# A change to a kernel

A Trainium2 kernel in raw Bass. Each change is traced through the code before it is run; then its result is given, and at the end why.

## The inputs

From the reference program:

~~~python
D_MODEL = 1024
BATCH = 1
SEQ = 256
DEPTH = 1
ATTN_HEADS = 6
ATTN_HEAD_DIM = 64
ATTN_WIDTH = ATTN_HEADS * ATTN_HEAD_DIM
MOBA_BLOCK = 256
MOBA_TOPK = 3
MOBA_QUERY_CHUNK = 64
SSD_HEADS = 6
SSD_HEAD_DIM = 64
SSD_WIDTH = SSD_HEADS * SSD_HEAD_DIM
SSD_GROUPS = 2
SSD_STATE = 128
SSD_CONV = 4
SSD_CHUNK = 128
XBC_WIDTH = SSD_WIDTH + 2 * SSD_GROUPS * SSD_STATE
POOL_WINDOWS = (2, 4, 8, 16)
POOL_GROUPS = len(POOL_WINDOWS)
POOL_GROUP_DIM = 64
POOL_WIDTH = POOL_GROUPS * POOL_GROUP_DIM
MIX_WIDTH = ATTN_WIDTH + SSD_WIDTH + POOL_WIDTH
IN_PROJ_WIDTH = 3 * ATTN_WIDTH + SSD_WIDTH + XBC_WIDTH + SSD_HEADS + POOL_WIDTH
FFN_HIDDEN = ((8 * D_MODEL // 3 + 255) // 256) * 256
NORM_EPS = 1e-6
NEG_INF = -1e30
CTX_LEN = 256
GRID_W = 64
N_HEADS = 8
HEAD_DIM = 64
D_ATTN = N_HEADS * 2 * HEAD_DIM
D_HYENA = D_MODEL
SHORT_CONV = 3
FILTER_EMB = 33
FILTER_ORDER = 64
DECAY_TARGET = 1e-2
FAST_DECAY_PCT = 0.3
SLOW_DECAY_PCT = 1.5
D_FF = 2816
ROPE_THETA = 10000.0
def setup_inputs(seed=0):
    out = dict(first_inputs(seed))
    for name, value in second_inputs(seed + 1).items():
        if name != "x":
            out[name + "_2"] = value
    return out
def setup_inputs(seed=0):
    import zlib
    import numpy as np
    out = dict(_drawn_inputs(seed))
    spreads = {}
    factors = {'conv_b': 3.688,
     'b_ada_2': 3.528,
     'norm_g_2': 4.758,
     'hy_conv_b_2': 8.0,
     'filt_b1_2': 6.502,
     'filt_b2_2': 5.885,
     'filt_b3_2': 4.794,
     'filt_freq_2': 8.0,
     'lambda_k1_2': 8.0,
     'subln_g_2': 8.0}
    for name, (base, spread) in spreads.items():
        noise = np.random.default_rng([zlib.crc32(name.encode()), seed]).standard_normal(out[name].shape)
        drawn = base * np.exp(spread * noise) if base else spread * noise
        out[name] = jnp.asarray(drawn.astype(out[name].dtype))
    for name, factor in factors.items():
        out[name] = (out[name] * factor).astype(out[name].dtype)
    return out
~~~

## The kernel

This version passes the check below. Parts that the changes do not touch are left out, as marked.

~~~python
from contextlib import ExitStack
import numpy as np
import concourse.bass as bass
from concourse import mybir
F32 = mybir.dt.float32
F32R = mybir.dt.float32r
ALU = mybir.AluOpType
ACT = mybir.ActivationFunctionType
AX = mybir.AxisListType
P = 128
D = 1024
KD = D // P
T = 256
FH = 2816
KH = FH // P
RAW = 5
HL = 3
BANKS = 4
# ... lines 19 to 21 left out
NT1 = 3
# ... lines 23 to 43 left out
def constants():
# ... lines 45 to 62 left out
    axis, half, i = p // 32 % 2, p // 16 % 2, p % 16
# ... lines 64 to 90 left out
    return dict(consts=c, rcount=rcount, rope=rope, dft=dft, filt_z=zt, decay=np.ascontiguousarray(decay))
# ... lines 92 to 96 left out
TURNED_IN = (2, 7)
TURNS = {
    "sq": dict(mix1=8, ffn1=4, pre2c=8, pre2x=8, post2=16, rows2=8, rows3=4),
# ... lines 100 to 109 stand in the diff
SQ1, PART1, ROOT1, INV1 = 96, 100, 102, 104
SQX, SQG, PARTX, ROOTX, INVX, TMPX = 106, 110, 114, 118, 122, 126
SQY, SQR, PARTY, ROOTY, INVY = 128, 136, 144, 152, 192
# ... lines 113 to 115 left out
PARTS2 = ((0, 0), (0, 1), (0, 2), (0, 3), (1, 0), (1, 1), (1, 2), (1, 3))
PAIRS2X, PAIRS2C = ((0, 1), (4, 1), (2, 4), (3, 4)), ((0, 1), (2, 1), (4, 1), (6, 1))
VALUES_IN = (5, 4, 5)
# ... lines 119 to 124 stand in the diff
SPECTRA_BANKS, BY_SCALAR = (5, 6, 1, 3, 5, 6, 1, 3), (4, 5)
SPECTRUM_AT = (10, 12, 14, 16)
GATE_AT = (0, 1, 4, 5, 2, 3, 6, 7)
# ... lines 128 to 130 left out
def since(kind, m):
    turns = list(TURNS[kind])
    return sum(TURNS[kind][t] for t in turns[:turns.index(m)])
class Slab:
    def __init__(self, name, j, src, at, kt, cols, k0, first, last, bank, oc):
        self.name, self.j, self.src, self.at, self.kt, self.cols = name, j, src, at, kt, cols
        self.k0, self.first, self.last, self.bank, self.oc = k0, first, last, bank, oc
# ... lines 138 to 154 left out
def plan():
    st = {"in1": stage_slabs("in1", N_IN1 - 1, banks=(0, 1))}
    for x in st["in1"]:
        x.j += 1
        x.bank = IN_BANKS[x.j]
# ... lines 160 to 162 left out
    st["up1"] = stage_slabs("up1", 2 * KH)
    st["down1"] = row_slabs_of("down1", KH)
    st["up2"] = stage_slabs("up2", 2 * KH, cols=2 * T)
    st["down2"] = half_slabs_of("down2", KH // 2)
    st["q2"] = stage_slabs("q2", banks=(0, 2))
    st["hy_x1"] = stage_slabs("hy_x1", banks=(1, 3))
    st["k2"] = stage_slabs("k2", cols=2 * T)
    st["v2"] = stage_slabs("v2", cols=2 * T)
    for name in WOVEN[:-1]:
        st[name] = stage_slabs(name, banks=(0, 1))
    for name in ("hy_out", "da_out"):
# ... lines 174 to 179 stand in the diff
        work += st[name]
    st["mixed"] = [x for pair in zip(st["q2"], st["hy_x1"]) for x in pair]
    work += st["mixed"]
    for name in ("k2", "v2") + WOVEN + ("da_out", "o2", "up3", "down3"):
        work += st[name]
    rides = {}
    for n in range(12):
        rides["up1", 3 * n + 5] = [n]
# ... lines 188 to 213 left out
def build(nc, d, out):
    st, work, ring = plan()
    with ExitStack() as ctx:
        def keep(name, shape, dt=F32):
            return ctx.enter_context(nc.sbuf_tensor(name, shape, dt))
        def place(at, name, shape, dt=F32):
            with ExitStack() as held:
                if at:
                    held.enter_context(nc.sbuf_tensor(f"below_{name}", [P, at // 4], F32))
                return held.enter_context(nc.sbuf_tensor(name, shape, dt))
        names = {}
        def sem(name):
            if name not in names:
                names[name] = ctx.enter_context(nc.semaphore(name))
            return names[name]
        KB = 1024
# ... lines 230 to 243 left out
        rinv = keep("rinv", [P, T])
        rtmp = keep("rtmp", [P, T])
        raw = keep("raw", [P, RAW, D])
        hi = keep("hi", [P, HL, D], F32R)
        lo = keep("lo", [P, HL, D], F32R)
        hsd = place(0, "hsd", [P, 2, 2 * D])
        spec_im = place(0, "spec_im", [P, KD, 2 * T])
        nl = keep("nl", [P, KD, 2 * T], F32R)
        proj = place(0, "proj", [P, KD, 2 * T])
        ygx = place(0, "ygx", [P, 2, D])
        nh = keep("nh", [P, KD, 2 * T], F32R)
        x_, c_ = slice(0, T), slice(T, 2 * T)
# ... lines 256 to 279 left out
        H = place(0, "H", [P, 2, KH, 2, T], F32R)
        sg = place(88 * KB, "sg", [P, 2, 2 * T])
# ... lines 282 to 314 left out
        pT2 = [place(at * KB, f"pT2_{n}", [P, 4, P]) for n, at in enumerate((90, 104))]
        dft = place(92 * KB, "dft_s", [P, 16, P])
        cvt = place(100 * KB, "cvt", [P, 4, T])
# ... lines 318 to 323 stand in the diff
        xgr = place(0, "xgr", [P, 2, D])
        squares = place(100 * KB, "squares", [P, 2, 512])
        diag = place(105 * KB, "diag", [P, 2, P])
# ... lines 327 to 340 left out
        ps = ctx.enter_context(nc.psum_tensor("ps", [P, 8, 512], F32))
# ... lines 342 to 349 left out
        hi_done, lo_done, slab_used = sem("hi_done"), sem("lo_done"), sem("slab_used")
        ada_used = sem("ada_used")
        bank_free = [sem(f"bank_free{b}") for b in range(BANKS)]
        block = ctx.enter_context(nc.Block())
# ... lines 354 to 364 stand in the diff
            return mod[:, 8 * q + k, s:s + 1]
        def gain_of(m, k):
            row = ["pre2x", "pre2c", "post2x", "post2c", "mod2x", "mod2c", "post_mix2", "pre3",
# ... lines 368 to 370 left out
        def _(sp):
            def load_x(half):
                w = slice(4 * half, 4 * half + 4)
# ... lines 374 to 390 left out
            for b, (tt, at, n) in enumerate(OUT_PARTS[:-1]):
                w = slice(at, at + n)
                sp.wait_ge(sem("x"), since("x", "rows3") + b + 1)
# ... lines 394 to 396 left out
        def _(pool):
# ... lines 398 to 400 left out
            def step(ins):
                nonlocal n
                n += 1
                ins.then_inc(sem("pool_step"), 1)
                pool.wait_ge(sem("pool_step"), n)
# ... lines 406 to 412 left out
            pool.wait_ge(slab_used, 2)
            pool.dma_start(cvec[:, :, :], d["cvec"]).then_inc(sem("c_landed"), 16)
            pool.wait_ge(sem("nh"), since("nh", "mix1") + KD)
            pool.wait_ge(sem("nl"), since("nl", "mix1") + KD)
# ... lines 417 to 444 left out
                    .then_inc(sem("xg_pool"), 1)
# ... lines 446 to 448 left out
            pool.wait_ge(sem("nl"), since("nl", "ffn1") + TURNS["nl"]["ffn1"])
# ... lines 450 to 486 left out
            pool.wait_ge(sem("hl_done"), 2 * KH)
# ... lines 488 to 498 left out
            pool.wait_ge(slab_used, st["down2"][-1].s + 1)
            pool.dma_start(rope[:, :, :], d["rope"]).then_inc(sem("rope_landed"), 16)
            pool.wait_ge(sem("gain_rows_landed"), 96)
            pool.wait_ge(slab_used, st["k2"][0].s + 1)
            pool.wait_ge(sem("kf_copied"), 6)
            pool.wait_ge(sem("kf_moved"), 2)
            pool.wait_ge(bank_free[3], st["down2"][-1].uses[3] + 1)
# ... lines 506 to 513 left out
            for x in st["hy_v"]:
                pool.wait_ge(bank_free[x.bank], x.use + 1)
                pool.tensor_tensor(u[:, x.j, :], u[:, x.j, :], cvt[:, x.j % 4, :], ALU.mult)\
                    .then_inc(sem("u_ready"), 1)
            for g in range(4):
# ... lines 519 to 526 left out
                if ft:
                    pool.wait_ge(sem("re_summed"), g + 1)
                    pool.wait_ge(sem("yf_ready"), g + 1)
                    for m, y in enumerate((proj, spec_im)):
# ... lines 531 to 533 left out
                        pool.tensor_tensor(high, low, high, ALU.subtract).then_inc(sem("folded"), 1)
            pool.wait_ge(sem("o2_ready"), 2 * HEADS2)
            pool.dma_start(gain_rows[:, :, :].rearrange("p n d -> p (n d)"),
                           gain_flat[3 * D:6 * D].unsqueeze(0).broadcast_to([P, 3 * D]))\
                .then_inc(sem("gain_rows_landed"), 16)
            pool.wait_ge(sem("gain_rows_landed"), 112)
            for b in range(2):
                w = slice(b * 512, b * 512 + 512)
# ... lines 542 to 547 stand in the diff
            def split(s):
                if s >= len(work):
                    return
                x = work[s]
                r, h, n = x.g % RAW, s % HL, x.kt * P
                act.wait_ge(raw_landed[r], 16 * (x.g // RAW) + 16)
                if s >= HL:
                    act.wait_ge(slab_used, s - HL + 1)
                act.activation(hi[:, h, 0:n], raw[:, r, 0:n], ACT.Copy).then_inc(hi_done, 1)
            def prime(n, func):
                act.activation(idle[:, n:n + 1], cc("one"), func)
            def got(x):
# ... lines 560 to 566 stand in the diff
                                   bias=0.0 if x.name == "up1" else small[:, SHIFT3 + q % 2:SHIFT3 + q % 2 + 1])\
                       .then_inc(sem("gate_open"), 1)
                elif x.j % 2 == 0:
                    if not q:
                        split(x.s + HL)
                    act.wait_ge(slab_used, x.s + 1)
                    if q >= 2:
                        act.wait_ge(sem("hl_done"), base + q - 1)
                    act.activation(sg[:, q % 2, 0:x.cols], got(x), ACT.Silu)\
                       .then_inc(bank_free[x.bank], 1)
                    if q:
                        split(x.s + HL)
                else:
                    split(x.s + HL)
                    act.wait_ge(bank_free[x.bank], x.use + 1)
                    act.activation(hidden(x, q, 0), gate_tile(x, q), ACT.Copy).then_inc(sem("hh_done"), 1)
            def feed(name):
# ... lines 584 to 589 stand in the diff
            def row_square(m, n, col, src, to=None):
                if n >= (2 if to is None else 1):
                    act.wait_ge(sem("sq"), since("sq", m) + n - (1 if to is None else 0))
                act.activation(squares[:, n % 2, :] if to is None else to, src, ACT.Square,
                               accum_out=small[:, col:col + 1]).then_inc(sem("sq"), 1)
            def row_root(m, n, parts, squared, col, part, to):
                act.wait_ge(sem("acc"), since("acc", m) + parts)
                act.wait_ge(sem("sq"), since("sq", m) + squared)
                act.activation(small[:, to:to + 1], small[:, col:col + 1], ACT.Sqrt,
                               scale=1.0 / D, bias=small[:, part:part + 1]).then_inc(sem("root"), 1)
            def bank_done(x, b, done):
                if b < 3:
                    act.wait_ge(sem("rows_done"), done + b + 1)
                else:
                    act.wait_ge(slab_used, x.s + 1)
            def pieces_rounded(m, between):
                if m == "pre3":
                    act.wait_ge(slab_used, st["o2"][-1].s + 1)
                    act.activation(nh[:, :, T:T + 2], mod[:, 6 * KD:7 * KD, 0:1].broadcast_to([P, KD, 2]), ACT.Copy)\
                       .then_inc(sem("nh"), 1)
# ... lines 610 to 613 left out
                       .then_inc(sem("nh"), 1)
# ... lines 615 to 618 left out
            def root(m, to=None, src=None, bias="eps"):
                act.wait_ge(sem("stat"), since("stat", m) + TURNS["stat"][m])
                act.activation(rtmp[:, :] if to is None else to, ps[:, STAT, 0:T] if src is None else src,
                               ACT.Sqrt, scale=1.0 / D, bias=cc(bias)).then_inc(sem("root"), 1)
# ... lines 623 to 625 left out
            for k in range(KD):
# ... lines 627 to 629 left out
                   .then_inc(sem("nh"), 1)
                if k == 3:
# ... lines 632 to 634 left out
                    act.activation(hi[:, 0, 0:512], raw[:, 0, 0:512], ACT.Copy).then_inc(sem("hi_half"), 1)
                    act.activation(hi[:, 0, 512:D], raw[:, 0, 512:D], ACT.Copy).then_inc(hi_done, 1)
# ... lines 637 to 643 left out
            def exps(t):
                for qt, (a, b) in enumerate(((0, 128), (128, 384))):
                    act.wait_ge(sem("nmax_ready"), 2 * t + qt + 1)
                    for h in range(2):
                        o = 4 * t + 2 * qt + h
                        act.activation(prob[:, t % 2, h, a:b], prob[:, t % 2, h, a:b], ACT.Exp,
                                       bias=small[:, 2 + o:3 + o], accum_out=small[:, 14 + o:15 + o])\
# ... lines 651 to 656 left out
            def turned(t):
                act.wait_ge(sem("pt_ready"), t + 1)
                act.activation(pT[:, t % 2, :, :], ps[:, 6:8, 0:384], ACT.Copy).then_inc(sem("pt_copied"), 1)
            def mixed_heads(t):
                act.wait_ge(sem("o1_ready"), t + 1)
                act.activation(nh[:, t, c_], ps[:, STAT, 0:T], ACT.Copy).then_inc(sem("o1_hi"), 1)
            for x in st["in1"]:
# ... lines 664 to 674 left out
                if p == 2:
# ... lines 676 to 682 left out
                    act.activation(dtA[0:6, 3, :], dtA[0:6, 3, :], ACT.Ln, bias=cc("one")[0:6, :])\
                       .then_inc(sem("dt_step"), 1)
                if 1 <= p <= 7:
                    j = p - 1
# ... lines 687 to 693 stand in the diff
                if p == 7:
                    act.wait_ge(sem("dte_arg"), 1)
                    act.activation(small[:, 64:70], small[:, 64:70], ACT.Exp).then_inc(sem("dte_ready"), 1)
# ... lines 697 to 701 left out
                if p == 9:
                    act.wait_ge(sem("conv1_done"), 7)
                    for w in (slice(0, NT1), slice(NT1, 7)):
                        act.activation(cT[:, w, :], cT[:, w, :], ACT.Silu).then_inc(sem("cT_ready"), 1)
# ... lines 706 to 710 left out
                if p == 11:
                    act.wait_ge(sem("ssd_made"), 2)
                    act.activation(btok[:, :, :], ps[:, STAT, 0:256].rearrange("p (g n) -> p g n", g=2),
                                   ACT.Copy).then_inc(sem("btok_copied"), 1)
                    act.wait_ge(sem("seg_ready"), 12)
                    act.activation(seg[:, :, :], seg[:, :, :], ACT.Exp).then_inc(sem("decay1_ready"), 1)
                if p == 13:
                    act.wait_ge(sem("ssd_made"), 4)
                    act.activation(prev[:, :], ps[:, 5, 0:384], ACT.Copy).then_inc(sem("prev_copied"), 1)
# ... lines 720 to 731 left out
                if p == 17:
                    act.wait_ge(sem("ystat_ready"), 1)
                    act.activation(yroot[:, :, :], streams(ps[:, 5, :]), ACT.Sqrt, scale=1.0 / 192,
                                   bias=cc("eps")).then_inc(sem("root_ready"), 1)
# ... lines 736 to 740 left out
                if p == 18:
                    for t in range(3):
                        act.wait_ge(sem("ymix_ready"), t + 1)
                        act.activation(nh[:, 3 + t, c_], yssd[:, t, :], ACT.Copy).then_inc(sem("ymix_hi"), 1)
# ... lines 745 to 810 left out
                    act.wait_ge(sem("xg_pool"), 2 + b + 1)
# ... lines 812 to 828 left out
            for k in range(KD):
                act.wait_ge(sem("piece_made"), since("piece_made", "pre2x") + k // 2 + 1)
                act.activation(nh[:, k, x_], ps[:, 4 + k // 2, k % 2 * T:k % 2 * T + T], ACT.Identity,
                               bias=shift_of("pre2x", k)).then_inc(sem("nh"), 1)
# ... lines 833 to 835 left out
                act.wait_ge(sem("rinv"), since("rinv", "pre2x") + 3 + b // 2)
# ... lines 837 to 852 left out
                act.wait_ge(sem("rinv"), since("rinv", "post2") + NORMS2.index((1, tt)) + 1)
# ... lines 854 to 856 left out
            def operand_pair(m, n, pairs, bank, cols):
                k0, gap = pairs[n]
                act.wait_ge(sem("piece_made"), since("piece_made", m) + n + 1)
                for j in range(2):
                    k = k0 + gap * j
                    act.activation(xv[:, k, :], ps[:, bank, j * T:j * T + T], ACT.Identity, scale=gain_of(m, k),
                                   bias=shift_of(m, k)).then_inc(sem("xg"), 1)
                act.wait_ge(sem("xg"), since("xg", m) + 2 * n + 2)
                act.activation(nh[:, k0:k0 + gap + 1:gap, cols], xv[:, k0:k0 + gap + 1:gap, :], ACT.Copy)\
                   .then_inc(sem("nh"), 1)
# ... lines 867 to 934 left out
                   .then_inc(sem("conv_mid"), 1)
# ... lines 936 to 987 left out
            for name in WOVEN:
                for x in st[name]:
# ... lines 990 to 1026 left out
                    if p == 34:
                        act.wait_ge(sem("oss_ready"), 2 * HEADS2)
                        act.activation(small[:, 208:224], small[:, 192:208], ACT.Sqrt, scale=1.0 / P,
                                       bias=cc("eps")).then_inc(sem("root_ready"), 1)
# ... lines 1031 to 1074 left out
            act.wait_ge(sem("x"), since("x", "rows3") + len(OUT_PARTS))
            act.dma_start(out[:, tt, at:at + n], xtok[:, tt, at:at + n]).then_inc(sem("out_landed"), 16)
        @block.vector
        def _(dve):
            n = 0
            def step(ins):
                nonlocal n
                n += 1
                ins.then_inc(sem("dve_step"), 1)
                return n
            def after(k):
                dve.wait_ge(sem("dve_step"), k)
# ... lines 1087 to 1099 left out
            def split(s):
                if s >= len(work):
                    return
                x = work[s]
                for m, g in x.chunks:
                    modulation(m, g)
                r, h, w = x.g % RAW, s % HL, x.kt * P
                dve.wait_ge(hi_done, s + 1)
                dve.tensor_tensor(lo[:, h, 0:w], raw[:, r, 0:w], hi[:, h, 0:w].bitcast(F32),
                                  ALU.subtract).then_inc(lo_done, 1)
            def got(x):
                return ps[:, x.bank, 0:x.cols]
            def up(x):
                q, base = x.j // 2, PAIRS[x.name]
# ... lines 1114 to 1120 stand in the diff
                        step(dve.tensor_copy(small[:, SHIFT3 + q % 2:SHIFT3 + q % 2 + 1], ps[:, x.bank, T:T + 1]))
                    dve.tensor_tensor(sg[:, q % 2, 0:T], ps[:, x.bank, x_], rinv[:, :], ALU.mult)\
                       .then_inc(bank_free[x.bank], 1)
                if x.name == "up3" and x.j % 2:
                    dve.wait_ge(slab_used, x.s + 1)
                    t, b = sg[:, q % 2, T:2 * T], small[:, SHIFT3 + 2 + q % 2:SHIFT3 + 3 + q % 2]
                    step(dve.tensor_copy(b, ps[:, x.bank, T:T + 1]))
                    k = step(dve.tensor_tensor(t, ps[:, x.bank, x_], rinv[:, :], ALU.mult))
                    after(k)
                    dve.wait_ge(sem("gate_open"), KH + q + 1)
                    dve.scalar_tensor_tensor(sg[:, q % 2, x_], t, b, sg[:, q % 2, x_], ALU.add, ALU.mult)\
                       .then_inc(bank_free[x.bank], 1)
                elif x.j % 2:
                    g = st[x.name][x.j - 1]
                    if x.name == "up1":
                        dve.wait_ge(sem("gate_open"), q + 1)
                    else:
                        dve.wait_ge(bank_free[g.bank], g.use + 1)
                    dve.wait_ge(slab_used, x.s + 1)
                    dve.tensor_tensor(sg[:, q % 2, 0:x.cols], sg[:, q % 2, 0:x.cols], got(x), ALU.mult)\
                       .then_inc(bank_free[x.bank], 1)
                if x.name == "up2" or x.j:
                    split(x.s + HL)
                if x.j % 2:
                    dve.wait_ge(sem("hh_done"), base + q + 1)
                    dve.tensor_tensor(hidden(x, q, 1), gate_tile(x, q), hidden(x, q, 0).bitcast(F32),
                                      ALU.subtract).then_inc(sem("hl_done"), 1)
            def reciprocal(m, to, src):
                dve.wait_ge(sem("root"), since("root", m) + 1)
                dve.reciprocal(to, src).then_inc(sem("rinv"), 1)
            def remainder(m, src, k, cols):
                dve.wait_ge(sem("nh"), since("nh", m) + k + 1)
                dve.scalar_tensor_tensor(nl[:, k, cols], src[:, k, :], shift_of(m, k), nh[:, k, cols].bitcast(F32),
                                         ALU.add, ALU.subtract).then_inc(sem("nl"), 1)
# ... lines 1155 to 1158 left out
            def row_inverse(m, n, col, to):
                dve.wait_ge(sem("root"), since("root", m) + n + 1)
                dve.reciprocal(small[:, to:to + 1], small[:, col:col + 1]).then_inc(sem("rinv"), 1)
            def piece(t, b):
                return t[:, b // 2, b % 2 * 512:b % 2 * 512 + 512]
            def bank_done(x, b, done):
                if b < 3:
                    dve.wait_ge(sem("rows_done"), done + b + 1)
                else:
                    dve.wait_ge(slab_used, x.s + 1)
            def taken(x, b, done):
                bank_done(x, b, done)
                dve.tensor_tensor(piece(xr, b), piece(xr, b), ps[:, b, :], ALU.add).then_inc(bank_free[b], 1)
# ... lines 1172 to 1180 left out
                dve.wait_ge(sem("rinv"), since("rinv", m) + n)
                dve.tensor_scalar(diag[:, tt, :], ident, small[:, col:col + 1], None, ALU.mult)\
                   .then_inc(sem("diag_ready"), 1)
            def piece_remainders(m):
                first = since("nh", m)
                if m == "pre3":
                    first += 1
                    dve.wait_ge(sem("nh"), first)
                    dve.tensor_tensor(nl[:, :, T:T + 2], mod[:, 6 * KD:7 * KD, 0:1].broadcast_to([P, KD, 2]),
                                      nh[:, :, T:T + 2].bitcast(F32), ALU.subtract).then_inc(sem("nl"), 1)
                for n, (bank, k0, kn, tt) in enumerate(PIECES):
                    tk = slice(tt * P, tt * P + P)
                    dve.wait_ge(sem("nh"), first + n + 1)
                    dve.tensor_tensor(nl[:, k0:k0 + kn, tk],
                                      ps[:, bank, 0:kn * P].rearrange("p (k n) -> p k n", k=kn),
                                      nh[:, k0:k0 + kn, tk].bitcast(F32), ALU.subtract).then_inc(sem("nl"), 1)
# ... lines 1197 to 1208 left out
            for k in range(KD):
                if k % 4 == 0:
                    dve.wait_ge(sem(f"x_landed{k // 4}"), 16)
                dve.wait_ge(sem("nh"), since("nh", "mix1") + k + 1)
                dve.scalar_tensor_tensor(nl[:, k, x_], xin[:, k, :], pc("norm_mix", k),
                                         nh[:, k, x_].bitcast(F32), ALU.mult, ALU.subtract)\
                   .then_inc(sem("nl"), 1)
                if k == 3:
                    for made, done, w in ((sem("hi_half"), sem("lo_half"), slice(0, 512)),
# ... lines 1218 to 1223 left out
            for m in range(1, 4):
                dve.wait_ge(sem("sq"), since("sq", "mix1") + 2 * m + 2)
# ... lines 1226 to 1230 left out
            dve.tensor_copy(dt_quarters[:, :], ps[:, 0, x_]).then_inc(sem("dt_by_vector"), 1)
            after(1)
# ... lines 1233 to 1236 left out
            def take_in(x):
                dve.wait_ge(slab_used, x.s + 1)
# ... lines 1239 to 1245 stand in the diff
                                                   pc("conv_w", 7 * (3 - lag) + j), cT[:, j, lag:T],
                                                   ALU.mult, ALU.add)
                    if lag < 3:
                        after(step(ins))
                ins.then_inc(sem("conv1_done"), 1)
            def masked(t):
                dve.wait_ge(sem("scores_ready"), t + 1)
                dve.scalar_tensor_tensor(prob[:, t % 2, :, :], ps[:, 2:4, 0:384], 0.125,
                                         cc("mask384", 384).unsqueeze(1).broadcast_to([P, 2, 384]),
# ... lines 1255 to 1278 left out
            def segments(j0, j1):
                for j in range(j0, j1):
                    ch, h = j // 6, j % 6
                    dve.scalar_tensor_tensor(seg[:, j, :], ps[:, (2, 3, 6)[j // 4], (j % 4) * P:(j % 4) * P + P],
                                             small[:, 40 + 6 * ch + h:41 + 6 * ch + h], cc("maskT", P),
                                             ALU.subtract, ALU.add).then_inc(sem("seg_ready"), 1)
# ... lines 1285 to 1303 left out
                    dve.wait_ge(sem("rinv"), since("rinv", "mix1") + 1)
# ... lines 1305 to 1459 left out
                    dve.wait_ge(sem("rinv"), since("rinv", "pre2c") + 1)
                if 10 <= x.j < 18:
                    k = x.j - 10
                    dve.scalar_tensor_tensor(xgc[:, k, :], ctxT[:, k, :], gain_of("pre2c", k), ric[:, :],
                                             ALU.mult, ALU.mult).then_inc(sem("xg"), 1)
# ... lines 1465 to 1482 left out
                dve.wait_ge(sem("rinv"), since("rinv", "pre2x") + b // 2 + 1)
                if b < 2:
                    dve.wait_ge(sem("xg_pool"), 2 + b + 1)
# ... lines 1486 to 1504 left out
                dve.wait_ge(sem("nh"), since("nh", "pre2x") + (k | 1) + 1)
                dve.scalar_tensor_tensor(nl[:, k, x_], ps[:, 4 + k // 2, k % 2 * T:k % 2 * T + T],
                                         shift_of("pre2x", k), nh[:, k, x_].bitcast(F32), ALU.add, ALU.subtract)\
                   .then_inc(sem("nl"), 1)
# ... lines 1509 to 1548 left out
                dve.wait_ge(sem("rinv"), since("rinv", "post2") + n + 1)
# ... lines 1550 to 1560 left out
                dve.wait_ge(sem("nh"), since("nh", m) + n + 1)
                dve.tensor_tensor(nl[:, k0:k0 + gap + 1:gap, cols], xv[:, k0:k0 + gap + 1:gap, :],
                                  nh[:, k0:k0 + gap + 1:gap, cols].bitcast(F32), ALU.subtract).then_inc(sem("nl"), 1)
# ... lines 1564 to 1608 left out
            for i in range(4):
                dve.wait_ge(sem("kf_ready"), (4, 4, 6, 8)[i])
                pair_remainder("mod2x", i, PAIRS2X, x_)
                if i == 1:
                    split(down2[-2].s + HL)
                if i == 2:
                    spectra(6)
# ... lines 1616 to 1622 stand in the diff
                dve.wait_ge(sem("conv_left"), k)
                dve.scalar_tensor_tensor(to[:, 0:T - 1], ps[:, x.bank, 1:T], pc("hy_w", 48 + j),
                                         to[:, 0:T - 1], ALU.mult, ALU.add).then_inc(bank_free[x.bank], 1)
            def rotated(x):
                base = 0 if x.name == "q2" else 8
                dve.wait_ge(slab_used, x.s + 1)
# ... lines 1629 to 1631 left out
                dve.stream_shuffle(part, ps[:, x.bank, x_], [(j + 16) % 32 for j in range(32)])\
                   .then_inc(sem("rot_part"), 1)
                dve.tensor_tensor(same, ps[:, x.bank, x_], rope[:, 0, :], ALU.mult)\
                   .then_inc(bank_free[x.bank], 1)
                dve.wait_ge(sem("rot_part"), base + x.j + 1)
                dve.tensor_tensor(part, part, rope[:, 1, :], ALU.mult).then_inc(sem("rot_sin"), 1)
                dve.wait_ge(sem("rot_sin"), base + x.j + 1)
                to = kT if x.name == "k2" else qT
                dve.wait_ge(bank_free[x.bank], x.use + 1)
                dve.tensor_tensor(to[:, x.j, x_], same, part, ALU.add).then_inc(sem("rot_done"), 1)
# ... lines 1642 to 1659 left out
            for x in st["v2"]:
                if x.j % 4 == 3:
                    o = 512 * (x.j // 4)
                    for tt in (2, 3):
                        if tt == 2:
                            dve.wait_ge(sem("v_done"), 3 * (x.j // 4) + 3)
                        else:
                            dve.wait_ge(slab_used, x.s + 1)
                        dve.tensor_copy(V[:, tt, o:o + 512], ps[:, tt, :]).then_inc(bank_free[tt], 1)
                split(x.s + HL)
            def mix_maps(r):
# ... lines 1671 to 1675 left out
                after(step(dve.reciprocal(small[:, inv:inv + 2], small[:, o:o + 2])))
                after(step(dve.tensor_scalar(small[:, 226:227], small[:, inv + 1:inv + 2], nlam,
# ... lines 1678 to 1680 left out
            def square_sum(r):
                dve.wait_ge(sem("otok_ready"), r + 1)
                if r >= 1:
                    dve.wait_ge(sem("oss_ready"), r)
                dve.tensor_tensor_reduce(out=rtmp[:, 0:P], in0=otok[:, r, :], in1=otok[:, r, :], scale=1.0,
# ... lines 1686 to 1692 stand in the diff
                                  ALU.mult).then_inc(sem("nmax2_ready"), 1)
            def spectrum(g):
                half, ft = g // 2, g % 2
                pair = "p (a n) -> p a n"
                w = slice(half * 512, half * 512 + 512)
                kr, ki = kre[:, ft, w].rearrange(pair, a=2), kim[:, ft, w].rearrange(pair, a=2)
                ur, ui = (ps[:, 2 + n, :].rearrange(pair, a=2) for n in range(2))
# ... lines 1700 to 1721 left out
            def epilogue(x):
# ... lines 1723 to 1726 left out
                elif x.name == "hy_out":
                    dve.wait_ge(slab_used, x.s + 1)
                    dve.wait_ge(sem("gates_ready"), 1)
                    dve.tensor_tensor(tT[:, x.j, :], gT[:, GATE_AT[x.j], :], got(x), ALU.mult)\
                       .then_inc(bank_free[x.bank], 1)
# ... lines 1732 to 1786 left out
            for x in st["da_out"]:
                dve.wait_ge(slab_used, x.s + 1)
                dve.tensor_tensor(tda[:, x.j % 4, :], gT[:, KD + GATE_AT[x.j], :], got(x), ALU.mult)\
                   .then_inc(bank_free[x.bank], 1)
                dve.wait_ge(bank_free[x.bank], x.use + 1)
                y = st["hy_out"][x.j]
                dve.wait_ge(bank_free[y.bank], y.use + 1)
# ... lines 1794 to 1799 left out
            def gained(m, b, row, squared):
                dve.wait_ge(sem("sq"), since("sq", m) + squared)
                dve.tensor_tensor(piece(yg, b), ps[:, b, :], gain_rows[:, row, b % 2 * 512:b % 2 * 512 + 512],
                                  ALU.mult).then_inc(bank_free[b], 1)
            def added_row(m, b, n, use):
                dve.wait_ge(sem("rinv"), since("rinv", m) + n % 4 + 1)
                dve.wait_ge(bank_free[b], use)
                dve.scalar_tensor_tensor(piece(xr, b), piece(yg, b), small[:, INV + n:INV + n + 1],
                                         piece(xr, b), ALU.mult, ALU.add).then_inc(sem("x"), 1)
            def next_gain(b):
                dve.wait_ge(sem("x"), since("x", "rows2") + b + 1)
# ... lines 1811 to 1827 left out
            added_row("rows2", 3, 1, free[3])
            next_gain(2)
            next_gain(3)
            piece_remainders("pre3")
            part("rows2", SUM + 4, 5, PART + 2)
            split(st["o2"][-2].s + HL)
            split(st["o2"][-1].s + HL)
            row_inverse("rows2", 2, ROOT + 2, INV + 2)
            diagonal("rows2", 3, 0, INV + 2)
            part("rows2", SUM + 6, 7, PART + 3)
            row_inverse("rows2", 3, ROOT + 3, INV + 3)
# ... lines 1839 to 1844 stand in the diff
            for tt in range(2):
                part("rows3", SUM + 8 + 2 * tt, 2 * tt + 1, PART + 4 + tt)
                for b in (2 * tt, 2 * tt + 1):
                    gained("rows3", b, 2, b + 1)
                row_inverse("rows3", tt, ROOT + 4 + tt, INV + 4 + tt)
                for b in (2 * tt, 2 * tt + 1)[:2 - tt]:
                    added_row("rows3", b, 4 + tt, free[b])
            for at in (512, 768):
                w = slice(at, at + 256)
                dve.wait_ge(bank_free[3], free[3])
# ... lines 1855 to 1857 left out
        def _(pe):
            mm = nc.tensor.matmul
            def begin(x):
                pe.wait_ge(lo_done, x.s + 1)
                if x.first and x.use:
                    pe.wait_ge(bank_free[x.bank], x.use)
            def products(x, k, x_hi, x_lo, first, last):
                h, wk, o = x.s % HL, slice(k * P, k * P + P), ps[:, x.bank, 0:x.cols]
# ... lines 1866 to 1870 left out
            def dense(x, cols=x_, ready=None, between=None, order=tuple(range(KD))):
                begin(x)
                for n, k in enumerate(order):
                    if between and n == KD - 1:
                        between()
                    if ready in TURNS["nl"]:
                        if n % 2 == 0:
                            pe.wait_ge(sem("nl"), since("nl", ready) + n // 2 + 1)
# ... lines 1879 to 1881 left out
                m.then_inc(slab_used, 1)
            def half_product(x, k, cols):
                h, wk, o = x.s % HL, slice(k * P, k * P + P), ps[:, x.bank, cols]
# ... lines 1885 to 1887 left out
            def dense_token_major(x):
                h, c = x.s % HL, x.j % 4
                pe.wait_ge(lo_done, x.s + 1)
                for tt in range(4):
                    if c == 0:
                        pe.wait_ge(bank_free[tt], x.uses[tt])
                    tk = slice(tt * P, tt * P + P)
                    for k in range(2):
                        wk, kk = slice(k * 512, k * 512 + 512), 2 * c + k
# ... lines 1897 to 1917 left out
            def row_slab(x, operand, ready=None, put=bank_products, free=None):
# ... lines 1919 to 1921 left out
                for b in range(4):
                    if free:
                        free(b)
                    elif x.first and x.uses[b]:
                        pe.wait_ge(bank_free[b], x.uses[b])
# ... lines 1927 to 1929 left out
                m.then_inc(slab_used, 1)
            def row_tail(slabs, operand, ready=None, put=bank_products, between=None):
                for b in range(4):
                    for x in slabs:
# ... lines 1934 to 1938 left out
                        if b == 3:
                            m.then_inc(slab_used, 1)
# ... lines 1941 to 1955 left out
            def hidden_ready(name):
                return lambda k: pe.wait_ge(sem("hl_done"), PAIRS[name] + k + 1)
            def turned_rows(m, gains, pooled, tail):
                for n, (bank, k0, kn, tt) in enumerate(PIECES):
                    if m == "pre3" and n < 2:
                        unread_products((6, 9)[n], 5, ident, ones)
                    if bank < 4:
                        pe.wait_ge(bank_free[bank], tail.uses[bank] + 1)
                    if tt:
                        pe.wait_ge(sem("xg"), gains + k0 // 4 + 1)
                    else:
                        pe.wait_ge(sem("xg_pool"), pooled + k0 // 4 + 1)
# ... lines 1968 to 1974 left out
                    o = mm(ps[:, 7, tt * P:tt * P + P], ones, diag[:, tt, :], start=True, stop=True)
                o.then_inc(sem("stat"), 1)
# ... lines 1977 to 1982 stand in the diff
                        o = products(x, k, nh[:, k, 0:x.cols], nl[:, k, 0:x.cols], k == 0, k == KD - 1)
                    o.then_inc(slab_used, 1)
                    yield x
            def gathered(m, acc, o):
                pe.wait_ge(sem("acc"), since("acc", m) + TURNS["acc"][m])
                return mm(o, ones, acc, start=True, stop=TURNS["acc"][m] == 7)
            SUM1 = ps[:, STAT, 0:T]
            def scores(t):
# ... lines 1991 to 1998 left out
                o.then_inc(sem("scores_ready"), 1)
# ... lines 2000 to 2039 left out
            def first_slab(x):
# ... lines 2041 to 2043 left out
                for half in range(2):
# ... lines 2045 to 2051 left out
                    for k in range(4 * half, 4 * half + 4):
                        wk = slice(k * P, k * P + P)
                        pe.wait_ge(sem("nl"), since("nl", "mix1") + k + 1)
# ... lines 2055 to 2211 left out
                    gathered("pre2c", ric[:, :], ps[:, 5, 0:T]).then_inc(sem("stat"), 1)
# ... lines 2213 to 2243 left out
            pe.wait_ge(sem("nl"), since("nl", "pre2c") + KD)
# ... lines 2245 to 2257 left out
                    pe.wait_ge(sem("nl"), since("nl", "pre2x") + k + 1)
# ... lines 2259 to 2311 left out
            def hidden_ready2(k):
                pe.wait_ge(sem("hl_done"), PAIRS["up2"] + k + 2)
# ... lines 2314 to 2317 left out
            def kernel_spectrum(n):
# ... lines 2319 to 2322 left out
                elif n >= 2:
                    pe.wait_ge(bank_free[b], st["down2"][-1].uses[b] + 1)
# ... lines 2325 to 2333 left out
            for i, x in enumerate(st["mixed"]):
# ... lines 2335 to 2342 left out
                if 6 <= i <= 9:
                    turn_pair("mod2c", i - 6, PAIRS2C, xc, 7 - i % 2, max(0, 2 * i - 14))
            for x in st["k2"]:
                dense(x, slice(0, 2 * T), "mod2c" if x.j == 0 else None)
# ... lines 2347 to 2349 left out
            def scores2(r):
                h, qt = r // 2, r % 2
                if r:
                    pe.wait_ge(sem("prob2_ready"), 2 * r)
                for m in range(2):
# ... lines 2355 to 2361 stand in the diff
                    pe.wait_ge(sem("pt2_copied"), r)
                for kt in range(4):
# ... lines 2364 to 2366 left out
            def values2(r):
# ... lines 2368 to 2371 left out
                else:
                    for tt in range(4):
                        pe.wait_ge(bank_free[tt], st["v2"][-1].uses[tt] + 1)
# ... lines 2375 to 2465 left out
def kernel(**inputs):
# ... lines 2467 to 2508 left out
    arrays = dict(
# ... lines 2510 to 2515 left out
        up2=pair_slabs(g["w_ff_in_2"][0, 0]), down2=(g["w_ff_out_2"][0, 0].reshape(KH // 2, 2, P, 2, 512)
                                                     .transpose(3, 0, 2, 1, 4).reshape(KH, P, D)),
        up3=pair_slabs(g["w_ff_in_2"][0, 1]), down3=g["w_ff_out_2"][0, 1].reshape(KH, P, D),
# ... lines 2519 to 2528 left out
~~~

## The check

Each version is built for the chip and then run in the instruction-level simulator with its race detector on. The run must end, and the outputs must be finite and agree with the reference within bounds. A version can fail by a data race, a semaphore race, a deadlock, NaN or inf, wrong values, a read of memory that it has not written, or a refusal by the build. The simulator fills memory that was never written with NaN and refuses most reads of bytes that still belong to an earlier tile.

## Change 1, to the kernel above

~~~diff
--- before.py
+++ after.py
@@ -100,10 +100,10 @@
     "acc": dict(ffn1=2, pre2c=7, pre2x=4, post2=8, rows2=4, rows3=2),
     "stat": dict(mix1=1, ffn1=1, pre2c=1, pre3=1),
     "root": dict(mix1=1, ffn1=2, pre2c=1, pre2x=4, post2=8, rows2=4, rows3=2),
-    "rinv": dict(mix1=1, ffn1=2, pre2c=1, pre2x=4, post2=8, rows2=4, rows3=2),
+    "rinv": dict(mix1=1, ffn1=3, pre2c=1, pre2x=4, post2=8, rows2=5, rows3=2),
     "xg": dict(ffn1=2, pre2c=8, pre2x=6, mod2x=8, mod2c=8, rows2=2),
-    "nh": dict(mix1=8, ffn1=6, pre2c=8, pre2x=8, mod2x=4, mod2c=4, pre3=7),
-    "nl": dict(mix1=8, ffn1=6, pre2c=8, pre2x=8, mod2x=4, mod2c=4, pre3=7),
+    "nh": dict(mix1=8, ffn1=6, pre2c=8, pre2x=8, mod2x=4, mod2c=4, pre3=7, norm3=8),
+    "nl": dict(mix1=8, ffn1=6, pre2c=8, pre2x=8, mod2x=4, mod2c=4, pre3=7, norm3=8),
     "piece_made": dict(ffn1=6, pre2x=4, mod2x=4, mod2c=4, pre3=6),
     "x": dict(final1=4, post2=8, rows2=4, rows3=5),
 }
@@ -119,6 +119,7 @@
 OUT_ORDER = (6, 7, 3, 4, 5, 0, 1, 2)
 SUM, ROOT, PART, INV = 96, 108, 114, 120
 SHIFT3 = 126
+NORMED3 = 14
 OUT_PARTS = ((0, 0, 512), (0, 512, 512), (1, 0, 512), (1, 512, 256), (1, 768, 256))
 PIECES = ((4, 0, 4, 0), (6, 0, 2, 1), (7, 2, 2, 1), (5, 4, 4, 0), (3, 4, 2, 1), (2, 6, 2, 1))
 PIECES_OF_PAIR = (2, 3, 5, 6)
@@ -174,6 +175,8 @@
         st[name] = stage_slabs(name)
     st["o2"] = row_slabs_of("o2", KD)
     st["up3"] = stage_slabs("up3", 2 * KH, cols=T + 2)
+    for x in st["up3"][NORMED3:]:
+        x.cols = 2 * T
     st["down3"] = row_slabs_of("down3", KH)
     work = []
     for name in ("in1", "out1", "up1", "down1", "up2", "down2"):
@@ -318,6 +321,8 @@
         yt = place(100 * KB, "yt", [P, 4, T])
         tT = place(50 * KB, "tT", [P, KD, T])
         tda = place(58 * KB, "tda", [P, 4, T])
+        xn3 = place(44 * KB, "xn3", [P, KD, T])
+        parts3 = place(52 * KB, "parts3", [P, 2, KD, T], F32R)
         xtok = xr
         gain_rows = place(70 * KB, "gain_rows", [P, 3, D])
         yg = place(92 * KB, "yg", [P, 2, D])
@@ -354,11 +359,15 @@
         PAIRS = {"up1": 0, "up2": KH, "up3": 2 * KH}
         STREAMS = ("x", "c")
         def hidden(x, q, half):
-            return H[:, 0, q, half, :] if x.cols <= T + 2 else H[:, :, q, half, :]
+            return H[:, :, q, half, :] if x.name == "up2" else H[:, 0, q, half, :]
         def streams(ap):
             return ap.rearrange("p (s n) -> p s n", s=2)
         def gate_tile(x, q):
-            return sg[:, q % 2, 0:T] if x.cols <= T + 2 else streams(sg[:, q % 2, :])
+            return streams(sg[:, q % 2, :]) if x.name == "up2" else sg[:, q % 2, 0:T]
+        def normed3(x):
+            return x.name == "up3" and x.j >= NORMED3
+        def left_of(x):
+            return sg[:, x.j // 2 % 2, x.j % 2 * T:x.j % 2 * T + T]
         def shift_of(m, k):
             q = {"pre2": 0, "mod2": 3, "pre3": 6}[m[:4]]
             s = 1 if m[-1] == "c" else 0
@@ -542,6 +551,13 @@
                 pool.wait_ge(sem("x"), since("x", "rows2") + b + 1)
                 pool.tensor_tensor(xgr[:, 0, w], xr[:, 0, w], gain_rows[:, 1, w], ALU.mult)\
                     .then_inc(sem("xg_pool"), 1)
+            pool.wait_ge(sem("nl"), since("nl", "pre3") + TURNS["nl"]["pre3"])
+            pool.wait_ge(sem("rinv"), since("rinv", "rows2") + TURNS["rinv"]["rows2"])
+            for pair in range(4):
+                w = slice(2 * pair, 2 * pair + 2)
+                step(pool.tensor_tensor(xn3[:, w, :], nh[:, w, x_].bitcast(F32), nl[:, w, x_].bitcast(F32), ALU.add))
+                pool.tensor_tensor(xn3[:, w, :], xn3[:, w, :], rinv[:, :].unsqueeze(1).broadcast_to([P, 2, T]),
+                                   ALU.mult).then_inc(sem("xg_pool"), 1)
         @block.scalar
         def _(act):
             act.dma_start(first[:, :], d["params"][:, 0:FIRST]).then_inc(sem("par_landed"), 16)
@@ -560,7 +576,18 @@
                 return ps[:, x.bank, 0:x.cols]
             def up(x):
                 q, base = x.j // 2, PAIRS[x.name]
-                if x.name != "up2" and x.j % 2 == 0:
+                if normed3(x):
+                    if x.j % 2 == 0:
+                        act.wait_ge(sem("hl_done"), base + q - 1)
+                    act.wait_ge(slab_used, x.s + 1)
+                    act.activation(left_of(x), ps[:, x.bank, 0:T], ACT.Copy).then_inc(sem("left_taken"), 1)
+                    split(x.s + HL)
+                    act.wait_ge(bank_free[x.bank], x.use + 1)
+                    if x.j % 2 == 0:
+                        act.activation(sg[:, q % 2, 0:T], sg[:, q % 2, 0:T], ACT.Silu).then_inc(sem("gate_open"), 1)
+                    else:
+                        act.activation(hidden(x, q, 0), gate_tile(x, q), ACT.Copy).then_inc(sem("hh_done"), 1)
+                elif x.name != "up2" and x.j % 2 == 0:
                     split(x.s + HL)
                     act.wait_ge(bank_free[x.bank], x.use + 1)
                     act.activation(sg[:, q % 2, 0:T], sg[:, q % 2, 0:T], ACT.Silu,
@@ -584,6 +611,11 @@
                 prime(1, ACT.Silu)
                 for x in st[name]:
                     up(x)
+                    if name == "up3" and 4 <= x.j < 4 + KD:
+                        k = x.j - 4
+                        act.wait_ge(sem("xg_pool"), 6 + k // 2 + 1)
+                        act.activation(parts3[:, 0, k, :], xn3[:, k, :], ACT.Identity, bias=shift_of("pre3", k))\
+                           .then_inc(sem("nh"), 1)
             def rounded(m, src, k, cols):
                 act.wait_ge(sem("xg"), since("xg", m) + k + 1)
                 act.activation(nh[:, k, cols], src[:, k, :], ACT.Identity, bias=shift_of(m, k)).then_inc(sem("nh"), 1)
@@ -687,7 +719,7 @@
                     act.wait_ge(sem("u1_done"), p + 1)
                     act.activation(cT[:, j, :], u1[:, XBC1 + j, :], ACT.Identity,
                                    scale=pc("conv_w", 21 + j), bias=pc("conv_b", j))\
-                       .then_inc(sem("conv1_tap"), 1)
+                       .then_inc(sem("conv_mid"), 1)
                 if p == 6:
                     act.wait_ge(sem("lam_dots"), 1)
                     act.activation(small[:, 82:84], small[:, 82:84], ACT.Exp).then_inc(sem("lam_exp"), 1)
@@ -1114,7 +1146,26 @@
                 if x.name != "up2" and x.j == 0:
                     split(x.s + HL)
                     dve.wait_ge(sem("stat"), since("stat", {"up1": "ffn1", "up3": "pre3"}[x.name]) + 1)
-                    after(step(dve.tensor_copy(rinv[:, :], ps[:, 7, 0:T])))
+                    dve.tensor_copy(rinv[:, :], ps[:, 7, 0:T]).then_inc(sem("rinv"), 1)
+                    m = {"up1": "ffn1", "up3": "rows2"}[x.name]
+                    dve.wait_ge(sem("rinv"), since("rinv", m) + TURNS["rinv"][m])
+                if normed3(x):
+                    dve.wait_ge(sem("left_taken"), x.j - NORMED3 + 1)
+                    o = dve.tensor_tensor(left_of(x), ps[:, x.bank, T:2 * T], left_of(x), ALU.add)
+                    if x.j % 2 == 0:
+                        o.then_inc(bank_free[x.bank], 1)
+                    else:
+                        k = step(o)
+                        dve.wait_ge(sem("gate_open"), KH + q + 1)
+                        after(k)
+                        dve.tensor_tensor(sg[:, q % 2, 0:T], sg[:, q % 2, 0:T], left_of(x), ALU.mult)\
+                           .then_inc(bank_free[x.bank], 1)
+                    split(x.s + HL)
+                    if x.j % 2:
+                        dve.wait_ge(sem("hh_done"), base + q + 1)
+                        dve.tensor_tensor(hidden(x, q, 1), gate_tile(x, q), hidden(x, q, 0).bitcast(F32),
+                                          ALU.subtract).then_inc(sem("hl_done"), 1)
+                    return
                 if x.name != "up2" and x.j % 2 == 0:
                     dve.wait_ge(slab_used, x.s + 1)
                     if x.name == "up3":
@@ -1239,7 +1290,7 @@
                 dve.tensor_tensor(u1[:, x.j, :], got(x), rinv[:, :], ALU.mult).then_inc(sem("u1_done"), 1)
             def conv_taps(j):
                 src = u1[:, XBC1 + j, :]
-                dve.wait_ge(sem("conv1_tap"), j + 1)
+                dve.wait_ge(sem("conv_mid"), j + 1)
                 dve.wait_ge(sem("u1_done"), XBC1 + j + 1)
                 for lag in (1, 2, 3):
                     ins = dve.scalar_tensor_tensor(cT[:, j, lag:T], src[:, 0:T - lag],
@@ -1616,7 +1667,7 @@
                     split(down2[-1].s + HL)
             spectra(7)
             def outer_taps(x, to, k):
-                dve.wait_ge(sem("conv_mid"), k)
+                dve.wait_ge(sem("conv_mid"), 7 + k)
                 j = x.at
                 dve.scalar_tensor_tensor(to[:, 1:T], ps[:, x.bank, 0:T - 1], pc("hy_w", j), to[:, 1:T],
                                          ALU.mult, ALU.add).then_inc(sem("conv_left"), 1)
@@ -1686,7 +1737,7 @@
                                          scalar=0.0, op0=ALU.mult, op1=ALU.add,
                                          accum_out=small[:, 192 + r:193 + r]).then_inc(sem("oss_ready"), 1)
             def largest(r):
-                dve.wait_ge(sem("s2_ready"), r + 1)
+                dve.wait_ge(sem("scores_ready"), NT1 + r + 1)
                 o = 228 + 2 * (r % 2)
                 after(step(dve.tensor_reduce(small[:, o:o + 2], ps[:, 4:6, :], AX.X, ALU.max)))
                 dve.tensor_scalar(small[:, 96 + 2 * r:98 + 2 * r], small[:, o:o + 2], -0.125, None,
@@ -1839,6 +1890,12 @@
             diagonal("rows2", 4, 1, INV + 3)
             for x in st["up3"]:
                 up(x)
+                if 5 <= x.j < 5 + KD:
+                    k = x.j - 5
+                    dve.wait_ge(sem("nh"), since("nh", "norm3") + k + 1)
+                    dve.scalar_tensor_tensor(parts3[:, 1, k, :], xn3[:, k, :], shift_of("pre3", k),
+                                             parts3[:, 0, k, :].bitcast(F32), ALU.add, ALU.subtract)\
+                       .then_inc(sem("nl"), 1)
             for x in st["down3"]:
                 split(x.s + HL)
             free = [n + 1 for n in st["down3"][0].uses]
@@ -1977,6 +2034,18 @@
             def fed(st_up, m):
                 for x in st_up:
                     begin(x)
+                    if normed3(x):
+                        if x.j == NORMED3:
+                            pe.wait_ge(sem("nl"), since("nl", "norm3") + KD)
+                        h = x.s % HL
+                        for k in range(KD):
+                            wk = slice(k * P, k * P + P)
+                            mm(streams(ps[:, x.bank, :]), hi[:, h, wk], parts3[:, :, k, :], start=k == 0, stop=False)
+                            o = mm(ps[:, x.bank, 0:T], lo[:, h, wk], parts3[:, 0, k, :], start=False,
+                                   stop=k == KD - 1)
+                        o.then_inc(slab_used, 1)
+                        yield x
+                        continue
                     for k in range(KD):
                         if x.j == 0 and k % 2 == 0:
                             pe.wait_ge(sem("nl"), since("nl", m) + PIECES_OF_PAIR[k // 2] + (m == "pre3"))
@@ -2355,7 +2424,7 @@
                     a = 64 * m
                     o = mm(ps[:, 4 + m, :], qT[a:a + 64, h, qt * P:qt * P + P],
                            kT[a:a + 64, h, :], start=True, stop=True)
-                o.then_inc(sem("s2_ready"), 1)
+                o.then_inc(sem("scores_ready"), 1)
             def turn2(r):
                 pe.wait_ge(sem("pmix_ready"), r + 1)
                 if r:
~~~

### Trace

1. Hunks in order.
 - TURNS: `rinv` ffn1 2→3, rows2 4→5; new last phase `norm3=8` in `nh` and `nl`.
 - `NORMED3 = 14`.
 - `plan`: up3 slabs j≥14 get `cols = 2 * T`.
 - New tiles: `xn3` at 44 KB, `parts3` at 52 KB.
 - `hidden` and `gate_tile` choose by name; `normed3` and `left_of` are added.
 - Pool: eight tensor_tensor ops building xn3, with four `xg_pool` increments.
 - Scalar `up`: new branch with `left_taken`; `feed` writes parts3[:,0].
 - Renames: `conv1_tap` into `conv_mid`, `s2_ready` into `scores_ready`.
 - Vector: rinv copy counted on `rinv`; new branch in `up`; parts3[:,1] written after up.
 - PE `fed`: new matmul loop for normed slabs.

2. Is the `rinv` count right? In ffn1 there were two row inverses, and the copy at up1 j=0 is the third; the wait is `since("rinv", m) + TURNS["rinv"][m]`, so since+3. For rows2, `row_inverse` n=0..3 makes four and the up3 copy makes five. rows3 inverses follow the up3 loop on the same engine. Printed waits use `since`, so later phases shift along. The step that was removed was used only by its own `after`, and other `after(step(...))` calls take returned counts; the literal `after(1)` stands long before up1. The counts agree.

3. Could the merged semaphores be met early? `conv_mid` first gets seven scalar increments (p=1..7, j=0..6), and `conv_taps(j)` waits j+1. The later user now waits `7 + k`, and line 934 increments on scalar too. `scores_ready` gets NT1=3 from `scores(t)`, t=0..2, then one per `scores2(r)`, all from PE; `largest` waits 4, 5, and so on. Each semaphore has one incrementing engine, in phases. Any waiters on these names in left-out lines remain unseen.

4. Do the new tiles overlap something live? H is 2·22·2·1024 = 90112 bytes, 88 KB; up3 uses only stream 0, 22·2·1 KB = 44 KB, bytes 0–44 KB. xn3 takes 8·1 KB, 44–52. parts3 takes 2·8·1 KB, 52–68. gain_rows starts at 70, sg at 88, yg at 92. That leaves tT at 50–58 and tda at 58–62. tda and tT feed the o2 operand; scalar's pre3 rounding begins after `act.wait_ge(slab_used, st["o2"][-1].s + 1)`, and pool waits for all seven pre3 `nl`. Parts3's writer on scalar is behind `xg_pool`, which follows those. Thus the old readers are finished. The addresses of tiles in omitted lines, xr among them, are not visible.

5. Does pool read finished data? It waits for `nl` since(pre3)+7; each vector remainder waited for its `nh` rounding, so both halves of columns 0:T are written. rinv is waited to the fifth rows2 count. For each pair, the add goes through `step`, which waits on pool_step, and then the in-place multiply runs. Operands are [P,2,256] with rinv broadcast by a zero step; all are SBUF, as the Trainium skill's PSUM page demands for this engine.
 The `xg_pool` base of 6 needs two counts each in ffn1, pre2x and rows2: the printed waits `2 + b + 1` with b<2 and the rows2 loop of two fit this, though the ffn1 increments are left out. Then k=0 waits 7, k=3 waits 8, k=7 waits 10: exactly the four new increments.

6. Is the value right? Old path: product times rinv, plus W times shift from column T. New path: (nh+nl)·rinv + shift before the product. `shift_of("pre3", k)` takes q=6 and s=0, matching `mod[:, 6 * KD:7 * KD, 0:1]`. parts3[:,0] is the rounded value, and parts3[:,1] is xn3 + shift minus it. No SHIFT3 bias is used for j≥14, and none is needed.

7. PE loop. `streams(ps[:, x.bank, :])` is [P,2,256] and the moving operand `parts3[:, :, k, :]` is [P,2,256]: 512 columns, one bank. The first, with start at k=0, clears the bank and writes all 512; `lo·parts3[:,0]` then adds to 0:T. Summing the halves gives hi·p_hi + lo·p_hi + hi·p_lo. No matmul with stop addresses columns T:2T; the Trainium skill's PSUM page states the last flag has no observable effect on hardware. `begin` waits `lo_done` and bank_free; at j=14 it waits `nl` norm3+8, and vector's `nl` implies scalar's `nh`.

8. Handshake at j=14 (q=7). Scalar waits hl_done 44+6=50, the count after q=5, which last used sg[:,1]. It waits slab_used, copies ps 0:T into sg[:,1,0:T], `left_taken`=1, splits, and waits bank_free use+1. Vector waits left_taken 1, adds ps T:2T, increments bank_free, then splits behind scalar's earlier hi split. Scalar runs Silu and `gate_open`.
 j=15: scalar copies into sg[:,1,T:2T]; `left_taken`=2. Vector adds in place as step k, waits gate_open 22+8=30, `after(k)`, multiplies, and increments bank_free once. Scalar then makes hidden half 0 and hh_done; vector forms half 1 and hl_done 52.
 j=16 (q=8): hl_done 51 covers q=6, whose T:2T held `t`. Last, j=43 (q=21): left_taken 30, gate_open 44, hl_done 66. Each slab gives one bank_free. Scalar and vector never read one bank at once: vector's PSUM read follows left_taken.

9. Can the interleaved preparation lock? After up(4), scalar waits xg_pool 7; pool needs only the rinv copy made at j=0. After up(5), vector waits norm3 nh 1, issued by scalar after its up(4), which does not need vector beyond slab 4. Middle trip: vector after up(8), k=3, waits the nh scalar issues after up(7). Last: vector after up(12), k=7, waits what scalar issues after up(11). PE waits for the eighth `nl` before slab 14 only; slabs 0 to 13 do not depend on it. At slab 12, vector needs only PE's slab 12, so the chain moves. In scalar's j=14, the split precedes the bank_free wait, so vector's own split wait on hi_done is fed.

10. Helper changes. `hidden` and `gate_tile` by name give the same views for up1 (T columns), up2 (2T) and early up3 (T+2), and single-stream views for the widened slabs. `got` is not called in the new branches. Widened cols leave bank and use numbers alone.

11. Weighing. No count, range or ordering disagrees in the printed lines. The riskiest new access is xn3/parts3 over 44–68 KB: the known occupants are closed by the wait on o2's last slab, while unseen placements leave some doubt. The next is sg reuse, closed by `act.wait_ge(sem("hl_done"), base + q - 1)`. The forecast is that the version will pass.

Verdict before the run: it passes the check (chance of passing: 83 in 100).

### Result

The version passed the check. It also gave the right result on a Trainium2 chip.

## Why change 1 passed

A near version failed with a data race:

~~~text
RaceCondition: Single-core race (core 0)
READ(xn3) without proper synchronization with prior op WRITE(xn3) which is Pool instruction #100, but this READ is only synchronized with Pool instructions through #99.
Prior Instruction I-1043 :  PL TensorTensor wait:S[rinv]>=22 out=[dt.float32@xn3_set:[[2048, 128], [1, 512]]] in=[dt.float32@nh_set:[[4096, 128], [512, 2], [1, 256]], dt.float32@nl_set:[[4096, 128], [512, 2], [1, 256]]] op=AluOpType.add  update:S[pool_step]++1
[cut]
~~~

From that version to this one:

~~~diff
--- before.py
+++ after.py
@@ -554,6 +554,6 @@
             pool.wait_ge(sem("nl"), since("nl", "pre3") + TURNS["nl"]["pre3"])
             pool.wait_ge(sem("rinv"), since("rinv", "rows2") + TURNS["rinv"]["rows2"])
-            for n in range(4):
-                w = slice(2 * n, 2 * n + 2)
+            for pair in range(4):
+                w = slice(2 * pair, 2 * pair + 2)
                 step(pool.tensor_tensor(xn3[:, w, :], nh[:, w, x_].bitcast(F32), nl[:, w, x_].bitcast(F32), ALU.add))
                 pool.tensor_tensor(xn3[:, w, :], xn3[:, w, :], rinv[:, :].unsqueeze(1).broadcast_to([P, 2, T]),
~~~

The easiest place to break is the Pool add followed by an in-place multiply of `xn3`. Only `step` orders them: it runs `n += 1` under `nonlocal n`, increments `pool_step`, then waits for `pool_step` to reach `n`. So `n` must still hold the number of all earlier Pool steps.

The near version wrote `for n in range(4)` in the same function. That reset `step`'s own counter on every trip, so its waits were for 1, 2, 3 and 4, although `pool_step` carries the earlier steps' increments too. Such a wait can be met before the new add has finished. The message fits: the write is the add, which waits `S[rinv]>=22` and updates `pool_step`, is Pool instruction #100, and the READ is synchronized only through #99. The reader is cut; likely it is the multiply.

With `for pair in range(4)` the counter survives, each wait asks for the add just issued, and the multiply reads finished bytes. The 22 recounts as 1+3+1+4+8+5.

The deciding rule is Python name scope in the code, with the message's demand that a read be synchronized with the prior write. Both Pool instructions start at partition 0, so each Q7 core reads only what it wrote itself; no chip run of the near version is shown, so whether it goes wrong on trn2 is open.

The trace in hindsight. The forecast was right, but step 5, which decided the risky place, never checked that `n` survives the loop; it only says the add "goes through `step`, which waits on pool_step".

Step 9 is false twice. "pool needs only the rinv copy": Pool also waits for seven pre3 `nl` counts. At slab 12 "vector needs only PE's slab 12": its `split` also waits `hi_done`, and its k=7 remainder waits norm3 `nh` 8.

Step 3's "line 934 increments" is false: the increment is printed just after that omitted span.

Step 3's doubt about hidden waiters, step 4's unseen placements and its claim that `tda` and `tT` feed o2, and step 5's ffn1 increments rested on left-out lines. The pass shows no fault from them in that run.

To carry over. When a loop is added around a helper that counts its own steps through `nonlocal`, check that no loop variable in the enclosing function reuses the counter's name, since the helper's waits then fall below the increments already made.
